# A change to a kernel

A Trainium2 kernel in Tile for eight cores. Each change is traced through the code before it is run; then its result is given, and at the end why.

## The inputs

From the reference program:

~~~python
D_MODEL = 1024
BATCH = 1
SEQ = 2048
DEPTH = 1
CHUNK = 64
D_MIX = 2 * D_MODEL
D_MLSTM = D_MIX // 2
D_CONV = D_MIX - D_MLSTM
N_HEADS = 4
HEAD_DIM = D_MLSTM // N_HEADS
CONV_WIDTH = 31
D_IN_PROJ = 5 * D_MLSTM + 2 * N_HEADS + 3 * D_CONV
EPS = 1e-6
M_INIT = -1e30
kernel_name = "hybrid_mlstm_conformer_conv_block"
_first_inputs = setup_float32
_narrow_inputs = setup_float32
_drawn_inputs = setup_float32
def setup_float32(seed: int = 0) -> dict:
    key = jax.random.key(0)
    ks = jax.random.split(key, 12)
    f32 = jnp.float32
    x = jax.random.normal(ks[0], (BATCH, SEQ, D_MODEL), f32)
    norm_g = 1.0 + 0.02 * jax.random.normal(ks[1], (DEPTH, D_MODEL), f32)
    w_in = jax.random.normal(ks[2], (DEPTH, D_MODEL, D_IN_PROJ), f32) * D_MODEL ** -0.5
    i_bias = 0.1 * jax.random.normal(ks[3], (DEPTH, N_HEADS), f32)
    f_bias = (jnp.linspace(3.0, 6.0, N_HEADS, dtype=f32)[None, :]
              + 0.1 * jax.random.normal(ks[4], (DEPTH, N_HEADS), f32))
    b_gates = jnp.concatenate([i_bias, f_bias], axis=-1)
    mh_norm_g = 1.0 + 0.02 * jax.random.normal(ks[5], (DEPTH, D_MLSTM), f32)
    conv_w = jax.random.normal(ks[6], (DEPTH, CONV_WIDTH, D_CONV), f32) * CONV_WIDTH ** -0.5
    conv_b = 0.02 * jax.random.normal(ks[7], (DEPTH, D_CONV), f32)
    conv_ln_g = 1.0 + 0.02 * jax.random.normal(ks[8], (DEPTH, D_CONV), f32)
    conv_ln_b = 0.02 * jax.random.normal(ks[9], (DEPTH, D_CONV), f32)
    w_out = jax.random.normal(ks[10], (DEPTH, D_MIX, D_MODEL), f32) * D_MIX ** -0.5
    final_norm_g = 1.0 + 0.02 * jax.random.normal(ks[11], (D_MODEL,), f32)
    return {"x": x, "norm_g": norm_g, "w_in": w_in, "b_gates": b_gates,
            "mh_norm_g": mh_norm_g, "conv_w": conv_w, "conv_b": conv_b,
            "conv_ln_g": conv_ln_g, "conv_ln_b": conv_ln_b, "w_out": w_out,
            "final_norm_g": final_norm_g}
def setup_float32(seed=0):
    import zlib
    import numpy as np
    out = dict(_first_inputs(seed))
    spreads = {}
    factors = {'norm_g': 2.764,
     'mh_norm_g': 7.209,
     'conv_b': 6.48,
     'conv_ln_g': 8.0,
     'conv_ln_b': 8.0,
     'final_norm_g': 2.828}
    for name, (base, spread) in spreads.items():
        noise = np.random.default_rng([zlib.crc32(name.encode()), seed]).standard_normal(out[name].shape)
        drawn = base * np.exp(spread * noise) if base else spread * noise
        out[name] = __import__('jax').numpy.asarray(drawn.astype(out[name].dtype))
    for name, factor in factors.items():
        out[name] = (out[name] * factor).astype(out[name].dtype)
    return out
def setup_float32(seed=0):
    out = dict(_narrow_inputs(seed))
    wider = {'mh_norm_g': 3.92, 'conv_ln_g': 5.44, 'conv_ln_b': 5.17, 'final_norm_g': 3.18}
    for name, times in wider.items():
        mean = out[name].mean()
        out[name] = (mean + times * (out[name] - mean)).astype(out[name].dtype)
    return out
def setup_float32(seed=0):
    import zlib
    import numpy as np
    out = dict(_drawn_inputs(seed))
    spreads = {}
    factors = {}
    for name, (base, spread) in spreads.items():
        noise = np.random.default_rng([zlib.crc32(name.encode()), seed]).standard_normal(out[name].shape)
        drawn = base * np.exp(spread * noise) if base else spread * noise
        out[name] = __import__('jax').numpy.asarray(drawn.astype(out[name].dtype))
    for name, factor in factors.items():
        out[name] = (out[name] * factor).astype(out[name].dtype)
    return out
def setup_inputs():
    return {k: jnp.asarray(v).astype(jnp.bfloat16) for k, v in setup_float32(0).items()}
~~~

## The kernel

This version passes the check below.

~~~python
import numpy as np
import ml_dtypes
import concourse.bass as bass
import concourse.tile as tile
from concourse import mybir
from concourse.libnrt import PhysicalAddress, get_dma_mask_from_physical, logical_to_physical_core_id
F32 = mybir.dt.float32
BF = mybir.dt.bfloat16
ACT = mybir.ActivationFunctionType
ALU = mybir.AluOpType
AX = mybir.AxisListType
GROUPS = [list(range(8))]
EPS = 1e-6
HC = ("core_a", "core_b")
def input_shard_spec():
    return {
        "conv_w": (None, None, HC),
        "conv_b": (None, HC),
        "conv_ln_g": (None, HC),
        "conv_ln_b": (None, HC),
        "mh_norm_g": (None, HC),
    }
def _const_tables():
    s = np.arange(128)
    idn = np.eye(128, dtype=np.float32)
    tri = (s[:, None] <= s[None, :]).astype(np.float32)
    neg = np.where(s[:, None] <= s[None, :], 0.0, -1e30).astype(np.float32)
    anti = np.zeros((128, 32), np.float32)
    for l in range(31):
        anti[30 - l, l] = 1.0
    mk = np.zeros((128, 16), np.float32)
    mk[s, s // 8] = 0.5
    f = np.concatenate([idn, tri, neg], 1)
    b = np.concatenate([idn, anti, mk], 1).astype(ml_dtypes.bfloat16)
    return f, b
def kernel(tc, ins, outs):
    nc = tc.nc
    pid = nc.partition_id()
    head = pid // 2
    half = pid % 2
    out = outs[0]
    x = ins["x"][0]
    win = ins["w_in"][0].rearrange("(k p) n -> p k n", p=128)
    wout_d = ins["w_out"][0].rearrange("(k p) n -> p k n", p=128)
    from contextlib import ExitStack
    with ExitStack() as es:
        P = es.enter_context(tc.tile_pool(name="main", bufs=1))
        XP = es.enter_context(tc.tile_pool(name="xp", bufs=2))
        WK = es.enter_context(tc.tile_pool(name="wk", bufs=2))
        SM = es.enter_context(tc.tile_pool(name="sm", bufs=1))
        PS = es.enter_context(tc.tile_pool(name="ps", bufs=8, space=bass.MemoryType.PSUM))
        DR = es.enter_context(tc.tile_pool(name="dr", bufs=1, space=bass.MemoryType.DRAM))
        def ps(shape, dt=F32):
            t = PS.tile([128, 512] if dt == F32 else [128, 1024], dt, tag="ps", name="ps")
            if len(shape) == 2:
                return t[:shape[0], :shape[1]]
            n = shape[1] * shape[2]
            return t[:shape[0], :n].rearrange("p (a b) -> p a b", b=shape[2])
        es.enter_context(tc.manual_schedule(engines={mybir.EngineType.PE, mybir.EngineType.DVE, mybir.EngineType.Activation, mybir.EngineType.Pool}))
        tf, tb = _const_tables()
        t_f = nc.inline_tensor(tf, name="ctabf")
        t_b = nc.inline_tensor(tb, name="ctabb")
        t_half = nc.inline_tensor(np.array([[0.0] * 128, [1.0] * 128], np.float32), name="chalf")
        def allgather(o, i, pat):
            with tc.collective(replica_groups=GROUPS, shared_outs=[o], sems=1) as cc:
                inc = cc.remote_dma_broadcast_einops(o, i, remote_sem=cc.sems[0], repeat=pat)
                cc.wait_inc(cc.sems[0], inc, acquire=[o])
        def alltoall(o, pairs, pat="R p S t -> S p R t"):
            with tc.collective(replica_groups=GROUPS, shared_outs=[o], sems=1) as cc:
                inc = 0
                for oo, ii in pairs:
                    inc += cc.remote_dma_broadcast_einops(oo, ii, remote_sem=cc.sems[0], rearrange=pat)
                cc.wait_inc(cc.sems[0], inc, acquire=[o])
        def rsqrt(o, i, n, p=128):
            nc.gpsimd.tensor_tensor(out=o, in0=i, in1=mhalf[:p, :n], op=ALU.pow)
        warm = P.tile([128, 512], BF, name="warm", tag="t_ct")
        nc.vector.memset(warm[:], 0.0)
        def warmup(n):
            pz = ps([128, 512])
            for i in range(n):
                nc.tensor.matmul(pz, warm[:, 0:128], warm[:], start=i == 0, stop=i == n - 1)
        warmup(6)
        onesf = P.tile([128, 128], F32, name="onesf")
        nc.vector.memset(onesf[:], 1.0)
        mhalf = SM.tile([128, 16], F32, name="mhalf")
        nc.vector.memset(mhalf[:], -0.5)
        va = P.tile([128, 8, 257], BF, name="va")
        nc.vector.memset(va[:, :, 256:257], 1.0)
        Z = SM.tile([128, 2, 48], BF, name="Z")
        nc.vector.memset(Z[:], 0.0)
        Pex = SM.tile([128, 9], F32, name="Pex")
        nc.vector.memset(Pex[:, 0:1], 0.0)
        gb = P.tile([128, 1024], BF, name="gb", tag="t_gb")
        nc.scalar.dma_start(gb[:], ins["norm_g"][0:1, :].partition_broadcast(128))
        cB = P.tile([128, 176], BF, name="cB")
        nc.scalar.dma_start(cB[:], t_b[:, :])
        idb, anti, mk = cB[:, 0:128], cB[:, 128:160], cB[:, 160:176]
        cwn = SM.tile([31, 256], BF, name="cwn")
        nc.scalar.dma_start(cwn[:], ins["conv_w"][0])
        xall = P.tile([128, 8, 1024], BF, name="xall", tag="xog")
        def xload(c):
            nc.sync.dma_start(xall[:, c, :], x[bass.ds(half * 1024 + c * 128, 128), :])
        wv = P.tile([128, 8, 261], BF, name="wv", tag="t_wv")
        nc.gpsimd.dma_start(wv[:, :, 256:261], win[:, :, bass.ds(head + 5120, 5)])
        xload(0)
        xload(1)
        xload(2)
        nc.sync.dma_start(wv[:, :, 0:256], win[:, :, bass.ds(head * 256 + 2048, 256)])
        xload(3)
        for c in range(4, 8):
            xload(c)
        hf = SM.tile([128, 1], F32, name="hf")
        nc.gpsimd.dma_start(hf[:], t_half[bass.ds(half, 1), :].rearrange("o p -> p o"))
        bgn = SM.tile([128, 2], BF, name="bgn")
        bgsrc = ins["b_gates"][0:1, :]
        nc.gpsimd.dma_start(bgn[:, 0:1], bgsrc[:, bass.ds(head, 1)].partition_broadcast(128))
        nc.gpsimd.dma_start(bgn[:, 1:2], bgsrc[:, bass.ds(head + 4, 1)].partition_broadcast(128))
        def wload(i, off):
            w = P.tile([128, 8, 256], BF, name=f"w{i}", tag=f"wog{i}")
            nc.sync.dma_start(w[:, :, :], win[:, :, bass.ds(head * 256 + off, 256)])
            return w
        pw = ps([128, 2, 32], BF)
        for m in range(2):
            nc.tensor.transpose(pw[:, m, 0:31], cwn[:, m * 128:(m + 1) * 128], anti[0:31, 0:31])
        uT = P.tile([128, 8, 1024], BF, name="uT")
        rs = SM.tile([128, 9, 3], F32, name="rs")
        G = SM.tile([128, 8, 2], F32, name="G")
        xs = [(xall[:, c, :], 128, 128 * c) for c in range(8)]
        xns = {}
        SPLIT = (0,)
        def xg(i):
            xt, n, _ = xs[i]
            xns[i] = XP.tile([128, 1024], BF, name="xn", tag="xn", bufs=3)
            nc.vector.tensor_tensor(xns[i][:n, :], xt[:n, :], gb[:n, :], ALU.mult)
        def sq(i):
            xt, n, _ = xs[i]
            junk = XP.tile([128, 1024], BF, name="junk", tag="junk")
            m = 560 if i in SPLIT else 1024
            nc.scalar.activation(junk[:n, :m], xt[:n, :m], ACT.Square, scale=1.0 / 32, accum_out=rs[:n, i, 0:1])
            if m < 1024:
                nc.vector.scalar_tensor_tensor(junk[:n, m:], xt[:n, m:], 1.0 / 1024, xt[:n, m:], ALU.mult, ALU.mult, accum_out=rs[:n, i, 2:3])
        def eps(i):
            n = xs[i][1]
            if i in SPLIT:
                nc.vector.scalar_tensor_tensor(rs[:n, i, 0:1], rs[:n, i, 0:1], EPS, rs[:n, i, 2:3], ALU.add, ALU.add)
            else:
                nc.vector.tensor_scalar(rs[:n, i, 0:1], rs[:n, i, 0:1], EPS, None, ALU.add)
            rsqrt(rs[:n, i, 1:2], rs[:n, i, 0:1], 1, n)
        def xn_(i):
            n = xs[i][1]
            nc.vector.tensor_scalar(xns[i][:n, :], xns[i][:n, :], rs[:n, i, 1:2], None, ALU.mult)
        def xT(i):
            _, n, col = xs[i]
            pa, pb = ps([128, 6, n], BF), ps([128, 2, n], BF)
            for k in range(8):
                nc.tensor.transpose(pa[:, k, :] if k < 6 else pb[:, k - 6, :], xns[i][:n, k * 128:(k + 1) * 128], idb[:n, :n])
            nc.vector.tensor_copy(uT[:, 0:6, col:col + n], pa)
            nc.scalar.copy(uT[:, 6:8, col:col + n], pb)
        def vproj(c):
            pv = ps([128, 261])
            for k in range(8):
                nc.tensor.matmul(pv, uT[:, k, 128 * c:128 * c + 128], wv[:, k, :], start=k == 0, stop=k == 7)
            nc.scalar.copy(va[:, c, 0:256], pv[:, 0:256])
            nc.scalar.copy(G[:, c, :], pv[:, 256:261:4])
        warmup(7)
        nc.vector.tensor_copy(Z[:, :, 8:39], pw[:, :, 0:31])
        zdr = DR.tile([256, 48], BF, name="zdr")
        nc.sync.dma_start(zdr[:].rearrange("(m p) k -> p m k", p=128), Z[:])
        sq(0)
        eps(0)
        xg(0)
        xn_(0)
        sq(1)
        eps(1)
        xg(1)
        wpad = P.tile([128, 16, 40], BF, name="wpad", tag="t_D")
        zv = zdr[:].rearrange("(g c) k -> c g k", c=16)
        for p_ in range(8):
            nc.sync.dma_start(wpad[p_::8, :, :], zv[:, :, 8 - p_:48 - p_])
        for c in range(8):
            if c + 2 < 8:
                sq(c + 2)
                if c > 1:
                    xg(c + 2)
            if c + 1 < 8 and c:
                xn_(c + 1)
            if not c:
                xn_(1)
            xT(c)
            if c < 1:
                warmup(1)
            if c + 2 < 8:
                eps(c + 2)
            if c < 2:
                xg(c + 2)
            if c:
                vproj(c - 1)
        vproj(7)
        wg = wload(0, 6152)
        wa = wload(1, 5128)
        cF = P.tile([128, 384], F32, name="cF")
        nc.sync.dma_start(cF[:], t_f[:, :])
        idf, tri, neg = cF[:, 0:128], cF[:, 128:256], cF[:, 256:384]
        wk = wload(2, 1024)
        Wb = P.tile([128, 16, 40, 16], BF, name="Wb", tag="t_wb")
        for g in range(16):
            nc.gpsimd.tensor_tensor(
                out=Wb[:, g, :, :],
                in0=wpad[:, g, :].unsqueeze(2).to_broadcast([128, 40, 16]),
                in1=mk.unsqueeze(1).to_broadcast([128, 40, 16]), op=ALU.mult)
        def projT(w, m, n0, nn):
            p = ps([128, nn])
            for k in range(8):
                nc.tensor.matmul(p, w[:, k, m * 128:(m + 1) * 128], uT[:, k, n0:n0 + nn], start=k == 0, stop=k == 7)
            return p
        nc.vector.tensor_tensor(G[:], G[:], bgn[:].unsqueeze(1).to_broadcast([128, 8, 2]), ALU.add)
        Gi, Gf = G[:, :, 0], G[:, :, 1]
        e1 = SM.tile([128, 8], F32, name="e1")
        nc.scalar.activation(e1[:], Gf, ACT.Abs)
        nc.scalar.activation(e1[:], e1[:], ACT.Exp, scale=-1.0)
        nc.scalar.activation(e1[:], e1[:], ACT.Ln, bias=1.0)
        lf = SM.tile([128, 8], F32, name="lf")
        nc.vector.scalar_tensor_tensor(lf[:], Gf, 0.0, e1[:], ALU.min, ALU.subtract)
        nc.vector.tensor_tensor_scan(Pex[:, 1:9], onesf[:, 0:8], lf[:], 0.0, ALU.mult, ALU.add)
        ct = P.tile([128, 2, 8, 128], BF, name="ct", tag="t_ct")
        cg = P.tile([128, 16, 132], BF, name="cg", tag="t_cg")
        def glu(m, n, mid=None):
            pg = projT(wg, m, 512 * n, 512)
            th = WK.tile([128, 512], BF, name="th", tag="th", bufs=3)
            nc.scalar.activation(th[:], pg, ACT.Tanh, scale=0.5)
            if mid:
                mid()
            pa = projT(wa, m, 512 * n, 512)
            nc.vector.scalar_tensor_tensor(
                ct[:, m, :, 64 * n:64 * n + 64].rearrange("c p j -> c j p"),
                th[:].rearrange("c (j p) -> c j p", p=8), 1.0,
                pa.rearrange("c (j p) -> c j p", p=8), ALU.add, ALU.mult)
            if n:
                for g in range(8 * m, 8 * m + 8):
                    (nc.gpsimd if m and g % 2 else nc.sync).dma_start(cg[:, g, 4:132], ct[16 * (g % 8):16 * (g % 8) + 16, g // 8, :, :])
        Fs = SM.tile([128, 9], F32, name="Fs")
        ap_ = SM.tile([128, 8], F32, name="ap_")
        aT = SM.tile([8, 128], F32, name="aT")
        adr = DR.tile([8, 128], F32, name="adr")
        cdr = DR.tile([8, 128], F32, name="cdr")
        def gates_f():
            pF = ps([128, 9])
            nc.tensor.matmul(pF, onesf[:], Pex[:], start=True, stop=False)
            nc.tensor.matmul(pF[:, 0:8], tri, lf[:], start=False, stop=True)
            nc.vector.tensor_copy(Fs[:], pF)
            nc.vector.tensor_tensor(ap_[:], Gi, Fs[:, 0:8], ALU.subtract)
        def gates_a():
            pA = ps([8, 128])
            nc.tensor.transpose(pA, ap_[:], idf)
            nc.vector.tensor_copy(aT[:], pA)
        glu(0, 0)
        glu(0, 1, gates_f)
        glu(1, 0, gates_a)
        pidv = nc.vector.partition_id()
        nc.scalar.dma_start(adr[:], aT[:])
        wzc = wload(3, 7176)
        wq = wload(4, 0)
        ar = P.tile([128, 1024], F32, name="ar", tag="t_ar")
        glu(1, 1)
        nc.scalar.dma_start(ar[:], adr[:].rearrange("(o c) t -> o (c t)", o=1).partition_broadcast(128))
        wo = P.tile([128, 16, 1024], BF, name="wout")
        hs = SM.tile([128, 64], BF, name="hs")
        hr = SM.tile([128, 8, 64], BF, name="hr")
        def halo_send():
            nc.scalar.copy(hs[:].rearrange("p (g j) -> p g j", j=4), cg[:, :, 128:132])
            allgather(hr[:], hs[:], "R p f -> S p R f")
        def halo_recv():
            nc.vector.tensor_scalar(cg[:, :, 0:4], hr[:, bass.ds(pidv // 2 * 2, 1), :].rearrange("p o (g j) -> p (o g) j", j=4), hf[:], None, ALU.mult)
        hm1 = SM.tile([128, 1], F32, name="hm1")
        nc.vector.tensor_scalar(hm1[:], hf[:], -1.0, 1e30, ALU.add, ALU.mult)
        cb = SM.tile([128, 256], BF, name="cb")
        nc.sync.dma_start(cb[:], ins["conv_b"][0:1, :].partition_broadcast(128))
        woz = P.tile([128, 8, 512], BF, name="woz")
        nc.sync.dma_start(woz[:, :, 0:256], win[:, :, bass.ds(head * 256 + 3072, 256)])
        nc.sync.dma_start(woz[:, :, 256:512], win[:, :, bass.ds(head * 256 + 4096, 256)])
        prm = SM.tile([128, 3, 2], BF, name="prm")
        for i, k in enumerate(("conv_ln_g", "conv_ln_b", "mh_norm_g")):
            nc.sync.dma_start(prm[:, i, :], ins[k][0].rearrange("(k p) -> p k", p=128))
        kT = P.tile([128, 2, 1024], BF, name="kT")
        kn = P.tile([128, 8, 256], BF, name="kn", tag="t_kn")
        kw1 = P.tile([128, 8, 256], BF, name="kw1", tag="t_kw")
        cm = P.tile([128, 1024], F32, name="cm", tag="t_cm")
        mlb = SM.tile([128, 8], F32, name="mlb")
        w1 = SM.tile([128, 8], F32, name="w1")
        so = SM.tile([128, 8], F32, name="so")
        for n in range(2):
            for m in range(2):
                p = projT(wk, m, 512 * n, 512)
                if m == 0:
                    nc.scalar.activation(kT[:, m, 512 * n:512 * n + 512], p, ACT.Copy, scale=1.0 / 16)
                else:
                    nc.vector.tensor_scalar(kT[:, m, 512 * n:512 * n + 512], p, 1.0 / 16, None, ALU.mult)
                if n == m == 0:
                    halo_send()
            if n == 0:
                nc.vector.tensor_tensor_scan(cm[:], ar[:], ar[:], -1e30, ALU.max, ALU.max)
                nc.vector.tensor_copy(mlb[:], cm[:].rearrange("p (c t) -> p c t", t=128)[:, :, 127])
                nc.vector.tensor_tensor(w1[:], ap_[:], mlb[:], ALU.subtract)
                nc.vector.tensor_tensor(so[:, 1:8], mlb[:, 0:7], mlb[:, 1:8], ALU.subtract)
                nc.scalar.activation(w1[:], w1[:], ACT.Exp)
                nc.scalar.activation(so[:, 1:8], so[:, 1:8], ACT.Exp)
                halo_recv()
        def kt(c):
            pk = ps([128, 2, 128], BF)
            for d in range(2):
                nc.tensor.transpose(pk[:, d, :], kT[:, d, c * 128:(c + 1) * 128], idb)
            nc.scalar.copy(kn[:, c, :], pk)
            nc.gpsimd.tensor_scalar(kw1[:, c, :], kn[:, c, :], w1[:, c:c + 1], None, ALU.mult)
        XL = P.tile([128, 16 * 515], BF, name="XL", tag="xog")
        Cb = XL[:, 0:4112].rearrange("p (c a b) -> p c a b", c=8, a=2)
        Cr8 = XL[:, 4112:8240].rearrange("p (r f) -> p r f", r=8)
        Cf = P.tile([128, 2, 2, 257], F32, name="Cf")
        Cx = P.tile([128, 516], BF, name="Cx")
        def rec(c, hooks=(None, None)):
            for d in range(2):
                pC = ps([128, 257])
                nc.tensor.matmul(pC, kw1[:, c, d * 128:(d + 1) * 128], va[:, c, :], start=True, stop=True)
                if c:
                    nc.vector.scalar_tensor_tensor(Cf[:, c % 2, d, :], Cf[:, 1 - c % 2, d, :], so[:, c:c + 1], pC, ALU.mult, ALU.add)
                else:
                    nc.scalar.copy(Cf[:, 0, d, :], pC)
                if hooks[d]:
                    hooks[d]()
            nc.scalar.copy(Cb[:, c + 1] if c < 7 else Cx[:, 0:514].rearrange("p (a b) -> p a b", a=2), Cf[:, c % 2])
        lng2 = SM.tile([128, 2, 2], F32, name="lng2")
        nc.vector.tensor_scalar(lng2[:], prm[:, 0:2, :], 0.5, None, ALU.mult)
        lng4 = SM.tile([128, 2, 2], F32, name="lng4")
        nc.vector.tensor_scalar(lng4[:], prm[:, 0:2, :], 0.25, None, ALU.mult)
        mhg = SM.tile([128, 2], F32, name="mhg")
        nc.vector.tensor_scalar(mhg[:], prm[:, 2, :], 0.5, None, ALU.mult)
        y = P.tile([128, 8, 256], BF, name="y", tag="t_y")
        st = SM.tile([128, 8, 2], F32, name="st")
        bss = SM.tile([128, 8, 2, 6], F32, name="bss")
        def bn(i, q0, q1):
            for q in range(q0, q1):
                nc.vector.bn_stats(bss[:, q, i, :], y[:, q, 128 * i:128 * i + 128])
        for b in range(4):
            p = ps([128, 512])
            for gi in range(4):
                g = 4 * b + gi
                for s in range(5):
                    nc.tensor.matmul(
                        p[:, gi * 128:(gi + 1) * 128], cg[:, g, 4 - s:132 - s],
                        Wb[:, g, 8 * s:8 * s + 8, :].rearrange("p q c -> p (q c)"),
                        start=s == 0, stop=s == 4)
            cs = slice(64 * b, 64 * b + 64)
            nc.vector.tensor_tensor(
                y[:, :, cs].rearrange("j q (g c) -> j g q c", c=16),
                p.rearrange("j (g q c) -> j g q c", q=8, c=16),
                cb[:, cs].rearrange("j (g c) -> j g c", c=16).unsqueeze(2).to_broadcast([128, 4, 8, 16]), ALU.add)
            kt(2 * b)
            kt(2 * b + 1)
            if b == 1:
                bn(0, 0, 5)
            elif b == 2:
                bn(0, 5, 8)
            elif b == 3:
                bn(1, 0, 8)
                for q in range(8):
                    nc.vector.bn_aggr(st[:, q, :], bss[:, q].rearrange("p i f -> p (i f)"))
            if b == 2:
                rec(0)
                rec(1)
        szc = P.tile([128, 2, 1024], BF, name="szc", tag="wog0")
        yn = P.tile([128, 8, 256], BF, name="yn", tag="wog1")
        cT = P.tile([128, 2, 1024], BF, name="cT", tag="wog2")
        rct = P.tile([128, 2, 1024], BF, name="rct", tag="wog3")
        rc = rct[:].rearrange("p m (P R t) -> p m P R t", P=2, R=8)
        cTs = cT[:].rearrange("p m (P S t) -> p m P S t", P=2, S=8)
        def zcproj(m, n):
            p = projT(wzc, m, 512 * n, 512)
            th = WK.tile([128, 512], BF, name="th", tag="th", bufs=3)
            nc.scalar.activation(th[:], p, ACT.Tanh, scale=0.5)
            return lambda: nc.vector.scalar_tensor_tensor(szc[:, m, 512 * n:512 * n + 512], th[:], 1.0, p, ALU.add, ALU.mult)
        z00 = zcproj(0, 0)
        sta = SM.tile([128, 4, 2, 16], F32, name="sta")
        allgather(sta[:].rearrange("p h a f -> p (h a) f"), st[:].rearrange("p q f -> p (q f)"), "R p f -> S p R f")
        rec(2)
        rec(3)
        z00()
        sv = sta[:, :, bass.ds(pidv % 2, 1), :].rearrange("p h o (q f) -> p f q (h o)", f=2)
        mv = SM.tile([128, 4, 8], F32, name="mv")
        dm = SM.tile([128, 8, 4], F32, name="dm")
        lr = SM.tile([128, 8], F32, name="lr")
        ln = (
            lambda: nc.vector.tensor_reduce(mv[:, 0, :], sv[:, 0], AX.X, ALU.add),
            lambda: nc.vector.scalar_tensor_tensor(dm[:], sv[:, 0], 4.0, mv[:, 0, :].unsqueeze(2).to_broadcast([128, 8, 4]), ALU.mult, ALU.subtract),
            lambda: nc.vector.tensor_tensor(dm[:], dm[:], dm[:], ALU.mult),
            lambda: nc.vector.scalar_tensor_tensor(dm[:], dm[:], 1.0 / 16, sv[:, 1], ALU.mult, ALU.add),
            lambda: nc.vector.tensor_reduce(mv[:, 1, :], dm[:], AX.X, ALU.add),
            lambda: nc.vector.tensor_scalar(mv[:, 1, :], mv[:, 1, :], 0.25, EPS, ALU.mult, ALU.add),
        )
        rec(4, (ln[0], ln[1]))
        z01 = zcproj(0, 1)
        rec(5, (ln[2], ln[3]))
        rec(6, (ln[4], ln[5]))
        rec(7)
        rsqrt(lr[:, 0:4], mv[:, 1, 0:4], 4)
        rsqrt(lr[:, 4:8], mv[:, 1, 4:8], 4)
        nc.vector.tensor_tensor(Cx[:, 514:516].bitcast(F32), cm[:, 1023:1024], Fs[:, 8:9], ALU.add)
        allgather(Cr8, Cx[:], "R p f -> S p R f")
        Cr = P.tile([128, 516], BF, name="Cr")
        nc.sync.dma_start(Cr[:].unsqueeze(1), Cr8[:, bass.ds(head * 2, 1), :])
        nc.vector.tensor_scalar(mv[:, 2, :], mv[:, 0, :], 0.25, None, ALU.mult)
        z01()
        z10 = zcproj(1, 0)
        for q in range(8):
            nc.vector.tensor_scalar(yn[:, q, :], y[:, q, :], mv[:, 2, q:q + 1], lr[:, q:q + 1], ALU.subtract, ALU.mult)
        z10()
        z11 = zcproj(1, 1)
        z11()
        qT = P.tile([128, 2, 1024], BF, name="qT")
        def qproj(m, n):
            p = projT(wq, m, 512 * n, 512)
            nc.scalar.copy(qT[:, m, 512 * n:512 * n + 512], p)
        def silu_t(m):
            pq = ps([128, 8, 128], BF)
            for q in range(8):
                nc.tensor.transpose(pq[:, q, :], yn[:, q, m * 128:(m + 1) * 128], idb)
            pt = pq.rearrange("p q j -> p j q")
            tv = XP.tile([128, 1024], BF, name="tv", tag="xn", bufs=3)
            nc.vector.tensor_scalar(tv[:].rearrange("p (j q) -> p j q", q=8), pt, lng4[:, 0, m:m + 1], lng4[:, 1, m:m + 1], ALU.mult, ALU.add)
            nc.vector.tensor_tensor(tv[:], tv[:], szc[:, m, :], ALU.mult)
            th2 = XP.tile([128, 1024], BF, name="th2", tag="junk")
            nc.scalar.activation(th2[:].rearrange("p (j q) -> p j q", q=8), pt, ACT.Tanh, scale=lng2[:, 0, m:m + 1], bias=lng2[:, 1, m:m + 1])
            return tv, th2
        def silu_d(m, tv, th2):
            nc.vector.tensor_scalar(th2[:], th2[:], 1.0, None, ALU.add)
            nc.vector.tensor_tensor(cT[:, m, :], th2[:], tv[:], ALU.mult)
        qproj(0, 0)
        s0 = silu_t(0)
        Mcb = SM.tile([128, 9], F32, name="Mcb")
        nc.vector.scalar_tensor_tensor(Mcb[:, 0:1], Cr[:, 514:516].bitcast(F32), hf[:], hm1[:], ALU.mult, ALU.add)
        nc.vector.tensor_scalar(cm[:], cm[:], Mcb[:, 0:1], None, ALU.max)
        nc.sync.dma_start(cdr[:].rearrange("c t -> (c t)").unsqueeze(0), cm[0:1, :])
        cmT = SM.tile([128, 8], F32, name="cmT")
        nc.sync.dma_start(cmT[:], cdr[:].rearrange("c t -> t c"))
        nc.vector.memset(wo[:, 0:16:4, 0:1], 0.0)
        for i in (2, 3, 0, 1):
            nc.sync.dma_start(wo[:, 4 * i:4 * i + 4, :], wout_d[:, 4 * i:4 * i + 4, :])
        fgb = P.tile([128, 1024], BF, name="fgb", tag="t_gb")
        nc.sync.dma_start(fgb[:], ins["final_norm_g"].rearrange("(o d) -> o d", o=1).partition_broadcast(128))
        nc.vector.tensor_copy(Mcb[:, 1:9], cm[:].rearrange("p (c t) -> p c t", t=128)[:, :, 127])
        al = SM.tile([128, 2, 8], F32, name="al")
        nc.vector.tensor_tensor(al[:, 0, 1:8], mlb[:, 0:7], Mcb[:, 1:8], ALU.subtract)
        nc.vector.tensor_scalar(al[:, 1, 1:8], Mcb[:, 1:8], Mcb[:, 0:1], -1.0, ALU.subtract, ALU.mult)
        nc.scalar.activation(al[:, :, 1:8], al[:, :, 1:8], ACT.Exp)
        cmv = cm[:].rearrange("p (c t) -> p c t", t=128)
        nm = P.tile([128, 8, 128], F32, name="nm", tag="t_ar")
        nc.vector.scalar_tensor_tensor(nm[:], cmv, -1.0, neg.unsqueeze(1).to_broadcast([128, 8, 128]), ALU.mult, ALU.add)
        D = P.tile([128, 8, 128], BF, name="D", tag="t_D")
        rb = P.tile([128, 8, 128], BF, name="rb", tag="t_rb")
        def dexp(c):
            nc.scalar.activation(D[:, c, :], nm[:, c, :], ACT.Exp, bias=ap_[:, c:c + 1])
        silu_d(0, *s0)
        qproj(1, 0)
        s1 = silu_t(1)
        silu_d(1, *s1)
        qproj(0, 1)
        qproj(1, 1)
        for c in range(4):
            dexp(c)
        qs = P.tile([128, 2, 1024], BF, name="qs", tag="t_kw")
        wT = P.tile([128, 8, 128], BF, name="wT")
        def rbexp(c):
            nc.scalar.activation(rb[:, c, :], cmv[:, c, :], ACT.Exp, scale=-1.0, bias=Mcb[:, c:c + 1])
        def scores(h4):
            p = ps([128, 4, 128])
            for ci in range(4):
                c = 4 * h4 + ci
                for d in range(2):
                    nc.tensor.matmul(p[:, ci, :], kT[:, d, c * 128:(c + 1) * 128], qT[:, d, c * 128:(c + 1) * 128], start=d == 0, stop=d == 1)
            nc.vector.tensor_tensor(wT[:, 4 * h4:4 * h4 + 4, :], D[:, 4 * h4:4 * h4 + 4, :], p, ALU.mult)
        def qsf(h4):
            cs = slice(512 * h4, 512 * h4 + 512)
            for d in range(2):
                nc.vector.tensor_tensor(qs[:, d, cs], qT[:, d, cs], rb[:, 4 * h4:4 * h4 + 4, :].rearrange("p c t -> p (c t)"), ALU.mult)
        cts = {}
        def cmb_t(c):
            t = cts[c] = WK.tile([128, 2, 257], BF, name="cmb")
            nc.scalar.activation(t[:], Cb[:, 0], ACT.Copy, scale=al[:, 1, c:c + 1])
        def cmb(c):
            t = cts[c]
            nc.vector.scalar_tensor_tensor(Cb[:, c], Cb[:, c], al[:, 0, c:c + 1], t[:], ALU.mult, ALU.add)
        ssq = SM.tile([128, 8], F32, name="ssqh")
        Dn = SM.tile([128, 8], F32, name="Dn")
        fac = SM.tile([128, 8], F32, name="fac")
        hmTt = P.tile([128, 2, 2, 8, 64], BF, name="hmTt", tag="t_cm")
        hmT = [hmTt[:, i] for i in range(2)]
        rh = [P.tile([128, 2, 8, 64], BF, name=f"rh{i}") for i in range(2)]
        thos, szs, hzs, pzs, ns = {}, {}, {}, {}, {}
        def oz(c):
            p = ps([128, 512])
            for k in range(8):
                nc.tensor.matmul(p, uT[:, k, 128 * c:128 * c + 128], woz[:, k, :], start=k == 0, stop=k == 7)
            tho = thos[c] = WK.tile([128, 512], BF, name="tho", tag="th", bufs=3)
            nc.scalar.activation(tho[:], p, ACT.Tanh, scale=0.5)
            pzs[c] = p
        def szf(c):
            tho, p = thos[c], pzs[c]
            sz = szs[c] = WK.tile([128, 256], BF, name="sz", bufs=3)
            nc.vector.scalar_tensor_tensor(sz[:], tho[:, 256:512], 1.0, p[:, 256:512], ALU.add, ALU.mult)
        def num(c):
            pn = ps([128, 257])
            nc.tensor.matmul(pn, wT[:, c, :], va[:, c, :], start=True, stop=False)
            for d in range(2):
                nc.tensor.matmul(pn, qs[:, d, c * 128:(c + 1) * 128], Cb[:, c, d, :], start=False, stop=d == 1)
            n_ = ns[c] = WK.tile([128, 256], BF, name="n_")
            nc.vector.scalar_tensor_tensor(n_[:], thos[c][:, 0:256], 1.0, pn[:, 0:256], ALU.add, ALU.mult)
            jk = WK.tile([128, 256], BF, name="jk")
            nc.scalar.activation(jk[:], n_[:], ACT.Square, scale=1.0 / 16, accum_out=ssq[:, c:c + 1])
            nc.vector.scalar_tensor_tensor(Dn[:, c:c + 1], pn[:, 256:257], pn[:, 256:257], em[:, c:c + 1], ALU.mult, ALU.max)
        def facf(c):
            sl = slice(c, c + 1)
            nc.vector.scalar_tensor_tensor(ssq[:, sl], Dn[:, sl], 4 * EPS, ssq[:, sl], ALU.mult, ALU.add)
            rsqrt(fac[:, sl], ssq[:, sl], 1)
        def hzf(c):
            hz = hzs[c] = WK.tile([128, 256], BF, name="hz", bufs=3)
            nc.vector.scalar_tensor_tensor(hz[:], ns[c][:], fac[:, c:c + 1], szs[c][:], ALU.mult, ALU.mult)
        def tr(c):
            hz = hzs[c]
            pt = ps([128, 2, 128], BF)
            for d in range(2):
                nc.tensor.transpose(pt[:, d, :], hz[:, d * 128:(d + 1) * 128], idb)
            hv = hmT[c // 4].rearrange("p d (c s) t -> p d c (s t)", s=2)
            nc.scalar.activation(hv[:, 0, c % 4, :], pt[:, 0, :], ACT.Copy, scale=mhg[:, 0:1])
            nc.scalar.activation(hv[:, 1, c % 4, :], pt[:, 1, :], ACT.Copy, scale=mhg[:, 1:2])
        def send(pi):
            alltoall(rh[pi][:], [(rh[pi][:, d], hmT[pi][:, d]) for d in range(2)])
        pp = {}
        def op_conv(pi, nh):
            p = pp[pi, nh] = ps([128, 512])
            res = pi and nh
            if res:
                nc.tensor.matmul(p, idb, xrt[:, pi, 512:1024], start=True, stop=False)
            for kt in range(8):
                l = rc[:, kt % 2, pi, 2 * (kt // 2):2 * (kt // 2) + 2, :].rearrange("p a t -> p (a t)")
                nc.tensor.matmul(p, l, wo[:, 8 + kt, nh * 512:(nh + 1) * 512], start=kt == 0 and not res, stop=False)
        def hm_a(pi):
            yft = P.tile([128, 2, 512], F32, name=f"yf{pi}", tag=("t_ct", "t_cg")[pi])
            yf, yf2 = yft[:, 0], yft[:, 1]
            s2 = SM.tile([128, 4], F32, name=f"s2{pi}")
            jk2 = XP.tile([128, 1024], BF, name="jk2", tag="junk")
            yo = P.tile([128, 1024], BF, name=f"yo{pi}", tag=("t_rb", "t_D")[pi])
            for nh in range(2):
                for kt in range(8):
                    l = rh[pi][:, kt % 2, 2 * (kt // 2):2 * (kt // 2) + 2, :].rearrange("p a t -> p (a t)")
                    nc.tensor.matmul(pp[pi, nh], l, wo[:, kt, nh * 512:(nh + 1) * 512], start=False, stop=kt == 7)
                if not pi and nh:
                    nc.vector.tensor_tensor(yf2, pp[pi, 1], xrt[:, pi, 512:1024], ALU.add)
                    pp[pi, 1] = yf2
                if nh == 0:
                    nc.vector.tensor_tensor(yf, pp[pi, 0], xrt[:, pi, 0:512], ALU.add)
                    nc.scalar.activation(jk2[:, 0:512], yf, ACT.Square, scale=1.0 / 32, accum_out=s2[:, 0:1])
                    nc.vector.tensor_tensor(yf, yf, fgb[:, 0:512], ALU.mult)
                    nc.vector.tensor_scalar(s2[:, 2:3], s2[:, 0:1], EPS, None, ALU.add)
                else:
                    nc.scalar.activation(jk2[:, 512:1024], pp[pi, 1], ACT.Square, scale=1.0 / 32, accum_out=s2[:, 1:2])
            nc.scalar.activation(s2[:, 1:2], s2[:, 1:2], ACT.Sqrt, bias=s2[:, 2:3])
            nc.vector.reciprocal(s2[:, 3:4], s2[:, 1:2])
            return yo, yf, s2
        def hm_b(pi, yo, yf, s2):
            nc.scalar.activation(yo[:, 0:512], yf, ACT.Copy, scale=s2[:, 3:4])
            nc.vector.scalar_tensor_tensor(yo[:, 512:1024], pp[pi, 1], s2[:, 3:4], fgb[:, 512:1024], ALU.mult, ALU.mult)
        og = [P.tile([128, 8, 1024], BF, name=f"og{i}", tag=("xog", "t_wb")[i]) for i in range(2)]
        SUBS = (range(0, 129, 32), (0, 8, 16, 32, 48, 64, 80, 96, 112, 128))
        SUBS = [list(zip(b[:-1], b[1:])) for b in SUBS]
        def gather(cc, pi, yo):
            o = og[pi]
            sems = cc.sems[pi * len(SUBS[0]):]
            for arm in tc.SwitchCoreId([mybir.EngineType.Pool, mybir.EngineType.SP], n=512):
                r = arm.logical % 8
                phys = [logical_to_physical_core_id(arm.logical - r + i, arm.node_id_4, trn_type="TRN2") for i in range(8)]
                masks = [get_dma_mask_from_physical(p, phys[0]) for p in phys]
                if r:
                    pa = PhysicalAddress.from_phys(phys[0], node_id=arm.node_id_4)
                    for j, (p0, p1) in enumerate(SUBS[pi]):
                        cc.remote_dma(o[p0:p1, r, :], yo[p0:p1, :], remote_sem=sems[j], pid=pa.pnc, routing_id=pa.rid, dma_engine_mask=masks[r])
                    continue
                if pi == 0:
                    cc.wait_entry_barrier(synchronizes=[og[0][:], og[1][:]])
                for a in range(2):
                    r0 = a * 1024 + pi * 512
                    nc.sync.dma_start(out[0, r0:r0 + 64, :], yo[64 * a:64 * a + 64, :])
                for j, (p0, p1) in enumerate(SUBS[pi]):
                    cc.wait_inc(sems[j], sum(m.bit_count() for m in masks[1:]), acquire=[o[p0:p1]])
                    r0 = (p0 // 64) * 1024 + pi * 512 + 64
                    nc.sync.dma_start(
                        out[0, r0:r0 + 448, :].rearrange("(R i) d -> i R d", R=7)[p0 % 64:p0 % 64 + p1 - p0],
                        o[p0:p1, 1:, :])
        alltoall(rct[:], [(rc[:, m, pi], cTs[:, m, pi]) for m in range(2) for pi in range(2)])
        oz(0)
        scores(0)
        nc.vector.tensor_scalar(Cb[:, 0], Cr[:, 0:514].rearrange("p (a b) -> p a b", a=2), hf[:], None, ALU.mult)
        for c in range(4):
            rbexp(c)
        cmb_t(1)
        cmb(1)
        qsf(0)
        for c in range(4, 8):
            dexp(c)
        em = SM.tile([128, 8], F32, name="em")
        nc.vector.tensor_tensor(em[:], Fs[:, 0:8], cmT[:], ALU.add)
        nc.scalar.activation(em[:], em[:], ACT.Exp, scale=-2.0)
        szf(0)
        oz(1)
        scores(1)
        cmb_t(2)
        cmb(2)
        szf(1)
        xrt = P.tile([128, 2, 1024], BF, name="xrt", tag="t_kn")
        for pi in range(2):
            for a in range(2):
                nc.sync.dma_start(xrt[64 * a:64 * a + 64, pi, :], x[bass.ds(pid * 64 + (a * 1024 + pi * 512), 64), :])
        for c in range(8):
            if c + 2 < 7:
                cmb_t(c + 3)
            if c + 2 < 8:
                oz(c + 2)
            if c > 1:
                tr(c - 2)
            num(c)
            if c + 2 < 7:
                cmb(c + 3)
            if c == 5:
                op_conv(0, 0)
            if c == 6:
                op_conv(0, 1)
                sqd = SM.tile([128, 1], F32, name="sqd")
                nc.scalar.activation(sqd[:], onesf[:, 0:1], ACT.Sqrt)
            facf(c)
            if c + 2 < 8:
                szf(c + 2)
            hzf(c)
            if c < 2:
                rbexp(2 * c + 4)
                rbexp(2 * c + 5)
            if c == 1:
                qsf(1)
            if c == 5:
                send(0)
        with tc.collective(replica_groups=GROUPS, shared_outs=[og[0][:], og[1][:], rh[1][:]], sems=sum(map(len, SUBS)) + 1) as cc:
            y0 = hm_a(0)
            tr(6)
            tr(7)
            inc = 0
            for d in range(2):
                inc += cc.remote_dma_broadcast_einops(rh[1][:, d], hmT[1][:, d], remote_sem=cc.sems[-1], rearrange="R p S t -> S p R t")
            cc.wait_inc(cc.sems[-1], inc, acquire=[rh[1][:]])
            hm_b(0, *y0)
            op_conv(1, 0)
            op_conv(1, 1)
            gather(cc, 0, y0[0])
            y1 = hm_a(1)
            hm_b(1, *y1)
            gather(cc, 1, y1[0])
~~~

## The check

Each version is built for the chip and then run in the instruction-level simulator with its race detector on. The run must end, and the outputs must be finite and agree with the reference within bounds. A version can fail by a data race, a semaphore race, a deadlock, NaN or inf, wrong values, a read of memory that it has not written, or a refusal by the build. The simulator fills memory that was never written with NaN and refuses most reads of bytes that still belong to an earlier tile. Tile gives a tile its slot at its first write; tiles of one tag take their slots in the order in which the code first writes them, while other ready work may be reordered; a deadlock over slots is found when the kernel is built. The race detector takes semaphore waits and drains, with what follows from them, as order. Queue order serves between TensorE's matmuls and transposes, except in the row-tile case below; on another engine it does not order a compute instruction's write after an earlier compute instruction's read, whatever the distance. It also counts as data races, when nothing orders them, two engines on one PSUM bank and 32-partition quadrant, reads included; two matmuls from different row tiles of one tiling mode into one bank and quadrant; and two Pool instructions in which different Q7 cores both read or both write the same 16 partitions, the cores being counted from each operand's start partition. A wait on an engine's compute instruction covers its earlier compute instructions. Most reads of SBUF or PSUM bytes last written under another tensor's name are refused, padding included.

## Change 1, to the kernel above

~~~diff
--- before.py
+++ after.py
@@ -459,10 +459,6 @@
             nc.scalar.activation(D[:, c, :], nm[:, c, :], ACT.Exp, bias=ap_[:, c:c + 1])
         silu_d(0, *s0)
         qproj(1, 0)
-        s1 = silu_t(1)
-        silu_d(1, *s1)
-        qproj(0, 1)
-        qproj(1, 1)
         for c in range(4):
             dexp(c)
         qs = P.tile([128, 2, 1024], BF, name="qs", tag="t_kw")
@@ -593,24 +589,27 @@
                     nc.sync.dma_start(
                         out[0, r0:r0 + 448, :].rearrange("(R i) d -> i R d", R=7)[p0 % 64:p0 % 64 + p1 - p0],
                         o[p0:p1, 1:, :])
-        alltoall(rct[:], [(rc[:, m, pi], cTs[:, m, pi]) for m in range(2) for pi in range(2)])
-        oz(0)
+        nc.vector.tensor_scalar(Cb[:, 0], Cr[:, 0:514].rearrange("p (a b) -> p a b", a=2), hf[:], None, ALU.mult)
         scores(0)
-        nc.vector.tensor_scalar(Cb[:, 0], Cr[:, 0:514].rearrange("p (a b) -> p a b", a=2), hf[:], None, ALU.mult)
         for c in range(4):
             rbexp(c)
         cmb_t(1)
+        qproj(0, 1)
+        qproj(1, 1)
+        oz(0)
         cmb(1)
         qsf(0)
-        for c in range(4, 8):
-            dexp(c)
         em = SM.tile([128, 8], F32, name="em")
         nc.vector.tensor_tensor(em[:], Fs[:, 0:8], cmT[:], ALU.add)
         nc.scalar.activation(em[:], em[:], ACT.Exp, scale=-2.0)
         szf(0)
+        cmb_t(2)
+        for c in range(4, 8):
+            dexp(c)
         oz(1)
         scores(1)
-        cmb_t(2)
+        for c in range(4, 8):
+            rbexp(c)
         cmb(2)
         szf(1)
         xrt = P.tile([128, 2, 1024], BF, name="xrt", tag="t_kn")
@@ -636,12 +635,14 @@
             facf(c)
             if c + 2 < 8:
                 szf(c + 2)
+            if c == 1:
+                s1 = silu_t(1)
             hzf(c)
-            if c < 2:
-                rbexp(2 * c + 4)
-                rbexp(2 * c + 5)
             if c == 1:
                 qsf(1)
+            if c == 2:
+                silu_d(1, *s1)
+                alltoall(rct[:], [(rc[:, m, pi], cTs[:, m, pi]) for m in range(2) for pi in range(2)])
             if c == 5:
                 send(0)
         with tc.collective(replica_groups=GROUPS, shared_outs=[og[0][:], og[1][:], rh[1][:]], sems=sum(map(len, SUBS)) + 1) as cc:
~~~

### Trace

1. The hunks in order.
 - (a) After `qproj(1, 0)`, the lines `s1 = silu_t(1)`, `silu_d(1, *s1)`, `qproj(0, 1)` and `qproj(1, 1)` leave. They touch tags xn, junk, wog2 (cT), two qT writes and three "ps" banks.
 - (b) The `alltoall(rct[:], ...)` and `oz(0)` leave the head. The `Cb[:, 0]` write goes before `scores(0)`.
 - (c) `qproj(0, 1)`, `qproj(1, 1)` and `oz(0)` are placed after `cmb_t(1)`.
 - (d) `cmb_t(2)` and then `dexp(4..7)` come after `szf(0)`.
 - (e) `rbexp(4..7)` comes before `cmb(2)` and leaves the loop.
 - (f) In the loop, `s1 = silu_t(1)` runs at c == 1 before `hzf(1)`; `silu_d(1, *s1)` and the alltoall run at c == 2.

2. qT is taken first. Does any reader of columns 512..1023 come before its writer? `scores(0)` has c = 0..3, so it reads columns 0..511, written by `qproj(0, 0)` and `qproj(1, 0)`, both still earlier. `scores(1)` reads c = 4..7, columns 512..1023; the two moved qproj calls come before `cmb(1)`, well ahead of it. `qsf(0)` reads 0..511, and `qsf(1)` at c == 1 reads 512..1023. Every half is written before its first read, and the operands are the same ones as before.

3. D and rb. `dexp(0..3)` comes before `scores(0)`, which reads `D[:, 0:4, :]`. `dexp(4..7)` now comes after `cmb_t(2)` but before `scores(1)`, which reads `D[:, 4:8, :]`. `rbexp(0..3)` comes before `qsf(0)`. `rbexp(4..7)` follows `scores(1)` and comes before the loop; formerly c = 0 gave 4, 5 and c = 1 gave 6, 7, so the same four columns are covered once. Their inputs `cmv` and `Mcb[:, 4..7]` are written before either place. The tile cm shares tag t_cm with hmTt, whose first write is in `tr(0)` at c == 2. The last cm readers, the rbexp calls, now lie further ahead of that write, so the slot release depends only on earlier code.

4. Cb and the cmb tiles. `cmb_t(1)` reads `Cb[:, 0]`; the write with `hf` is now the first line of the block, so it precedes. Tag cmb has two slots: cmb_t(1), cmb(1), cmb_t(2), cmb(2), then at c = 0 cmb_t(3). The third allocation waits for the reader `cmb(1)`, already issued; at c = 4 cmb_t(7) waits for cmb(5), issued at c = 2. `num(0)` needs `Cb[:, 0]`, `num(1)` needs cmb(1), and `num(3)` needs cmb(3) from c = 0. None is missing.

5. Slots of tag th, three of them. oz(0), oz(1), then oz(2) at c = 0 take three in turn, the first ones coming from zcproj tiles whose readers z01, z10 and z11 were issued earlier. At c = 1, oz(3) needs the slot of tho 0, whose last readers are `szf(0)` and `num(0)`, both issued. At c = 5, oz(7) needs tho 4, last read in num(4). Tag sz holds c, c+1 and c+2 while `hzf(c)` is pending: three slots, three tiles. silu_t uses neither tag.

6. PSUM: can the fixed engine order close a cycle over the eight banks? Before the loop the banks go to scores(0), qproj, qproj, oz(0), oz(1) and scores(1). Their readers are the wT multiply, the ACT copies, and the tanh with `szf(0)` and `szf(1)`; each stands close behind its writer. At c = 1: oz(3), num(1), then `szf(3)` releases oz(3)'s bank; after that silu_t(1) takes one bank, [128, 8, 128] bf16 = 2048 bytes. Its two readers, the DVE tensor_scalar and the ACT Tanh, follow inside silu_t itself. At c = 2, oz(4), tr(0) and num(2) are at most three live. At c = 5 and 6, the two op_conv banks stay open until hm_a, as tr(5) and num(7) go by; that gives four or so live. No allocation needs a release issued later on its own queue.

7. Bank sharing in silu_t(1): ACT and DVE both read `pt`. The Trainium skill's page on PSUM says that reads against reads in one bank and quadrant collide too. Tile orders same-bank pairs of two engines within one tensor, so the pair is serialized. The move changes the neighbours, not that edge.

8. Lifetimes stretched by moving silu_t(1). It reads yn (tag wog1), szc (wog0), lng4 and lng2. Does a later tile of these tags get written in between? wog0 and wog1 have only the w tiles before them and nothing after. tv takes tag xn with three slots, and nobody writes xn after it. th2 takes junk with two slots: th2 of m = 0, th2 of m = 1, then jk2 of hm_a(0) and hm_a(1). The first jk2 waits for the readers in `silu_d(0, *s0)`, the second for those in `silu_d(1, *s1)`, both issued in or before the loop. The name `s1` is bound at c == 1 and used at c == 2. Python sees it in the same function scope.

9. The alltoall. It sends `cTs[:, m, pi]` for m = 0, 1. cT m = 0 is written by `silu_d(0, *s0)`, m = 1 by `silu_d(1, *s1)` on the line before. It fills rct (tag wog3, after wzc, whose last reader is z11's projection, issued earlier). The first reader of `rc` is `op_conv(0, 0)` at c == 5, after `cc.wait_inc(cc.sems[0], inc, acquire=[o])` from c == 2. So no reader moves ahead of the arrival.

10. Could the later collective hang or mix its semaphore with `send(0)`? All eight cores run the same order: Cr8 gather, rct alltoall, send(0), the final collective. Each uses its own `tc.collective` with `sems=1`, and the order among them is unchanged. A core at c == 2 sends before it waits, and what its send needs (silu_d(1), silu_t(1), zcproj, sta) does not depend on rct. If the wait sits on Pool, the rsqrt for c = 3 is held, but that rsqrt feeds only `hzf(3)`, not any core's rct send. The internals of `tc.collective` are not printed, and nothing in the diff changes how it is called.

11. `hzf(1)` after silu_t(1) on DVE: hzf needs fac from Pool, and silu_t needs PE transposes of yn, ready long before. PE's next is oz(4), whose bank is free. `qsf(1)` needs rb 4..7, which lie ahead on ACT. No wait points backwards.

12. Weighing: only order changes, with the same operands, shapes and arithmetic. The riskiest new access is the op_conv read of `rc` at c == 5 from an exchange now started at c == 2; the acquire on rct closes it, and `silu_d(1, *s1)` stands before its send. A small doubt stays with the unprinted collective internals. The forecast is a pass.

Verdict before the run: it passes the check (chance of passing: 90 in 100).

### Result

The version passed the check.

## Why change 1 passed

A near version read memory that it had not written, or went out of bounds:

~~~text
concourse.bass_interp.WorkerFailure: Worker process crashed during simulation: 1 (exit code 1), 2 (exit code 1), 3 (exit code 1), 4 (exit code 1), 5 (exit code 1), 6 (exit code 1), 7 (exit code 1), 8 (exit code 1)
Worker 1 raised RuntimeError: Attempt to read data for sbuf tensor XL_662 (id: 72) accessed memory that's potentially conflicting with
- xall_145 (line 100, id: 15)
(The other workers' errors are in this exception's `raised`, and on stderr.)
~~~

From that version to this one:

~~~diff
--- before.py
+++ after.py
@@ -590,4 +590,5 @@
                         out[0, r0:r0 + 448, :].rearrange("(R i) d -> i R d", R=7)[p0 % 64:p0 % 64 + p1 - p0],
                         o[p0:p1, 1:, :])
+        nc.vector.tensor_scalar(Cb[:, 0], Cr[:, 0:514].rearrange("p (a b) -> p a b", a=2), hf[:], None, ALU.mult)
         scores(0)
         for c in range(4):
@@ -597,5 +598,4 @@
         qproj(1, 1)
         oz(0)
-        nc.vector.tensor_scalar(Cb[:, 0], Cr[:, 0:514].rearrange("p (a b) -> p a b", a=2), hf[:], None, ALU.mult)
         cmb(1)
         qsf(0)
~~~

The easiest place to break was slot 0 of `Cb`. `XL` takes tag `xog` after `xall`. `rec(c)` fills `Cb[:, c + 1]` for c = 0..6 and sends c = 7 to `Cx`, so it writes slots 1..7. The gather fills only `Cr8`, elements 4112..8239. Elements 0..513 of `XL` are written solely by the `nc.vector.tensor_scalar(Cb[:, 0], Cr[:, 0:514]...)` line, and the first read is the `ACT.Copy` of `Cb[:, 0]` in `cmb_t(1)`.

In this version that write opens the block, so `cmb_t(1)`, `cmb_t(2)` and later reads all depend on it. The near version has it after `oz(0)`, hence after `cmb_t(1)`; an access traced earlier gets no dependency on a write traced later. Its message says `XL_662` was read where bytes still belong to `xall_145`. The message does not name the instruction, but `cmb_t(1)` is the only reader of `XL` that the moved line passes. The two printed hunks, moving that one line, are the whole difference.

The deciding rule is the check's: most reads of bytes belonging to an earlier tile are refused. Other moves keep producers ahead: both `qproj` calls precede `scores(1)`, `dexp(4..7)` precedes it, `rbexp(4..7)` precedes `qsf(1)`, and `silu_d(1, *s1)` precedes the exchange whose `acquire=[o]` orders `op_conv(0, 0)`.

The trace in hindsight. Step 4 decided it: "the write with `hf` is now the first line of the block, so it precedes". That is the line the near version lacks in time, though step 12 ranked the `rc` read as riskier.

Step 10 rested on a guess, "If the wait sits on Pool, the rsqrt for c = 3 is held". By the settled facts, `cc.wait_inc` as called here executes nothing and holds no engine; this core's later accesses of `rct` wait, and the rsqrt for c = 3 is not held by it. Its doubt about unprinted collective internals is settled for the simulator by the pass. Step 10 is also false where it gives every collective `sems=1`: the final one has `sems=sum(map(len, SUBS)) + 1`, which is 4 + 9 + 1 = 14; the diff does not touch it, so the verdict did not suffer. The slot counts in steps 5 and 8 and the 2048 bytes in step 6 recount correctly. A run on a chip: not run.

To carry over. When reads and writes of a tile that reuses another tile's tag are reordered, list which code fills each slice, and check that the one write of a separately filled slice, here `Cb[:, 0]`, stands before its first reader.
